# Expert-weight prefetch schedule around the start of the final-layer-norm stage of the MoE loop, within the shared `q8` pool

A Trainium2 kernel in Tile, reviewed for correctness before it was run.

## The reference

~~~python
import jax, jax.numpy as jnp
from jax import lax
import numpy as np
D_MODEL = 1024
BATCH = 1
SEQ = 1024
DEPTH = 1
HG_HEADS = 4
HG_DK = 128
HG_DV = 128
HG_CHUNK = 64
HG_QK_WIDTH = HG_HEADS * HG_DK
HG_V_WIDTH = HG_HEADS * HG_DV
ATT_Q_HEADS = 8
ATT_KV_HEADS = 2
ATT_GROUP = ATT_Q_HEADS // ATT_KV_HEADS
ATT_HEAD_DIM = 64
ATT_Q_WIDTH = ATT_Q_HEADS * ATT_HEAD_DIM
ATT_KV_WIDTH = ATT_KV_HEADS * ATT_HEAD_DIM
WINDOW = 128
ATT_BLOCK = 128
PROJ_SIZES = (HG_QK_WIDTH, HG_QK_WIDTH, HG_V_WIDTH, HG_V_WIDTH,
              ATT_Q_WIDTH, ATT_KV_WIDTH, ATT_KV_WIDTH, D_MODEL, D_MODEL)
PROJ_WIDTH = sum(PROJ_SIZES)
N_GROUPS = 4
EXPERTS_PER_GROUP = 8
N_EXPERTS = N_GROUPS * EXPERTS_PER_GROUP
TOP_K_IN_GROUP = 2
D_EXPERT = 512
MOE_BLOCK = 256
DN_ALPHA = (2.0 * DEPTH) ** 0.25
DN_BETA = (8.0 * DEPTH) ** -0.25
LN_EPS = 1e-5
RMS_EPS = 1e-6
NEG_INF = -1e30
kernel_name = "hybrid_hgrn2_swa_hiermoe_deepnorm"
def layer_norm(x, g, b):
    xf = x.astype(jnp.float32)
    mu = jnp.mean(xf, axis=-1, keepdims=True)
    var = jnp.mean(jnp.square(xf - mu), axis=-1, keepdims=True)
    return ((xf - mu) * lax.rsqrt(var + LN_EPS) * g.astype(jnp.float32) + b.astype(jnp.float32)).astype(x.dtype)
def hgrn2(q, f_logit, inp, g, lb, norm_w):
    B, S, _ = q.shape
    nc = S // HG_CHUNK
    f32 = jnp.float32
    qf = jax.nn.silu(q.astype(f32))
    f = lb + (1.0 - lb) * jax.nn.sigmoid(f_logit.astype(f32))
    logf = jnp.log(f)
    k = 1.0 - f
    def to_chunks(t, d):
        return t.reshape(B, nc, HG_CHUNK, HG_HEADS, d).transpose(1, 0, 3, 2, 4)
    qc = to_chunks(qf, HG_DK)
    kc = to_chunks(k, HG_DK)
    lc = to_chunks(logf, HG_DK)
    vc = to_chunks(inp.astype(f32), HG_DV)
    tri = jnp.tril(jnp.ones((HG_CHUNK, HG_CHUNK), dtype=bool))
    def step(state, xs):
        qb, kb, vb, lb_c = xs
        b = jnp.cumsum(lb_c, axis=2)
        o_inter = jnp.einsum('bhtk,bhkv->bhtv', qb * jnp.exp(b), state)
        diff = b[:, :, :, None, :] - b[:, :, None, :, :]
        decay = jnp.exp(jnp.where(tri[:, :, None], diff, -jnp.inf))
        scores = jnp.einsum('bhtk,bhtsk,bhsk->bhts', qb, decay, kb)
        o_intra = jnp.einsum('bhts,bhsv->bhtv', scores, vb)
        b_last = b[:, :, -1:, :]
        new_state = (jnp.exp(b_last[:, :, 0, :])[..., None] * state
                     + jnp.einsum('bhsk,bhsv->bhkv', kb * jnp.exp(b_last - b), vb))
        return new_state, o_inter + o_intra
    s0 = jnp.zeros((B, HG_HEADS, HG_DK, HG_DV), f32)
    _, o = lax.scan(step, s0, (qc, kc, vc, lc))
    o = o.transpose(1, 0, 3, 2, 4).reshape(B, S, HG_HEADS, HG_DV)
    o = o * lax.rsqrt(jnp.mean(jnp.square(o), axis=-1, keepdims=True) + RMS_EPS) * norm_w.astype(f32)
    o = o * jax.nn.silu(g.astype(f32).reshape(B, S, HG_HEADS, HG_DV))
    return o.reshape(B, S, HG_V_WIDTH).astype(q.dtype)
def sliding_window_attention(q, k, v, sinks):
    B, S, _ = q.shape
    nb = S // ATT_BLOCK
    f32 = jnp.float32
    qb = q.reshape(B, nb, ATT_BLOCK, ATT_KV_HEADS, ATT_GROUP, ATT_HEAD_DIM)
    pad = ((0, 0), (ATT_BLOCK, 0), (0, 0))
    kp = jnp.pad(k, pad).reshape(B, nb + 1, ATT_BLOCK, ATT_KV_HEADS, ATT_HEAD_DIM)
    vp = jnp.pad(v, pad).reshape(B, nb + 1, ATT_BLOCK, ATT_KV_HEADS, ATT_HEAD_DIM)
    kb = jnp.concatenate([kp[:, :-1], kp[:, 1:]], axis=2)
    vb = jnp.concatenate([vp[:, :-1], vp[:, 1:]], axis=2)
    scale = ATT_HEAD_DIM ** -0.5
    scores = jnp.einsum('bnqhgd,bnkhd->bnhgqk', qb, kb).astype(f32) * scale
    dist = (jnp.arange(ATT_BLOCK)[:, None] + ATT_BLOCK - jnp.arange(2 * ATT_BLOCK)[None, :])
    key_pos = jnp.arange(nb)[:, None] * ATT_BLOCK - ATT_BLOCK + jnp.arange(2 * ATT_BLOCK)[None, :]
    valid = ((dist >= 0) & (dist < WINDOW))[None] & (key_pos >= 0)[:, None, :]
    slopes = jnp.exp2(-8.0 * (jnp.arange(ATT_Q_HEADS, dtype=f32) + 1.0) / ATT_Q_HEADS)
    alibi = slopes.reshape(ATT_KV_HEADS, ATT_GROUP, 1, 1) * dist.astype(f32)
    logits = jnp.where(valid[None, :, None, None], scores - alibi, NEG_INF)
    sink_col = jnp.broadcast_to(sinks.astype(f32).reshape(ATT_KV_HEADS, ATT_GROUP, 1, 1),
                                logits.shape[:-1] + (1,))
    probs = jax.nn.softmax(jnp.concatenate([logits, sink_col], axis=-1), axis=-1)[..., :-1]
    out = jnp.einsum('bnhgqk,bnkhd->bnqhgd', probs.astype(v.dtype), vb)
    return out.reshape(B, S, ATT_Q_WIDTH)
def hierarchical_moe(x, w_rg, b_rg, w_re, b_re, w_gate, w_up, w_down):
    B, S, D = x.shape
    T = B * S
    A = T * TOP_K_IN_GROUP
    P = A + N_EXPERTS * MOE_BLOCK
    NB = P // MOE_BLOCK
    f32 = jnp.float32
    xt = x.reshape(T, D)
    glog = (xt @ w_rg + b_rg).astype(f32)
    gprob = jax.nn.softmax(glog, axis=-1)
    gval, gsel = lax.top_k(glog, 1)
    gw = jnp.take_along_axis(gprob, gsel, axis=-1)
    elog = (xt @ w_re + b_re).astype(f32).reshape(T, N_GROUPS, EXPERTS_PER_GROUP)
    elog_sel = jnp.take_along_axis(elog, gsel[:, :, None], axis=1)[:, 0]
    top_v, top_i = lax.top_k(elog_sel, TOP_K_IN_GROUP)
    weights = gw * jax.nn.softmax(top_v, axis=-1)
    expert_id = (gsel * EXPERTS_PER_GROUP + top_i).astype(jnp.int32)
    flat_e = expert_id.reshape(-1)
    flat_tok = jnp.repeat(jnp.arange(T, dtype=jnp.int32), TOP_K_IN_GROUP)
    flat_w = weights.reshape(-1)
    order = jnp.argsort(flat_e)
    se = flat_e[order]
    counts = jnp.bincount(flat_e, length=N_EXPERTS)
    padded = ((counts + MOE_BLOCK - 1) // MOE_BLOCK) * MOE_BLOCK
    start = jnp.cumsum(counts) - counts
    pend = jnp.cumsum(padded)
    pstart = pend - padded
    dest = pstart[se] + (jnp.arange(A) - start[se])
    slot_tok = jnp.zeros((P,), jnp.int32).at[dest].set(flat_tok[order])
    slot_w = jnp.zeros((P,), f32).at[dest].set(flat_w[order])
    block_expert = jnp.clip(jnp.searchsorted(pend, jnp.arange(NB) * MOE_BLOCK, side='right'),
                            0, N_EXPERTS - 1)
    xbuf = xt[slot_tok].reshape(NB, MOE_BLOCK, D)
    def expert_block(args):
        xb, e = args
        h = jax.nn.silu(xb @ w_gate[e]) * (xb @ w_up[e])
        return h @ w_down[e]
    ybuf = lax.map(expert_block, (xbuf, block_expert)).reshape(P, D)
    y = jnp.zeros((T, D), x.dtype).at[slot_tok].add(ybuf * slot_w[:, None].astype(x.dtype))
    return y.reshape(B, S, D)
def setup_inputs(seed: int = 0) -> dict:
    key = jax.random.key(seed)
    ks = jax.random.split(key, 20)
    n = jax.random.normal
    f32 = jnp.float32
    L = DEPTH
    return {
        "x": n(ks[0], (BATCH, SEQ, D_MODEL), f32),
        "lb_logits": 0.1 * n(ks[1], (DEPTH + 1, HG_QK_WIDTH), f32),
        "w_in": n(ks[2], (L, D_MODEL, PROJ_WIDTH), f32) * D_MODEL ** -0.5,
        "hg_norm_w": 1.0 + 0.02 * n(ks[3], (L, HG_DV), f32),
        "sinks": 0.5 * n(ks[4], (L, ATT_Q_HEADS), f32),
        "w_branch_a": n(ks[5], (L, HG_V_WIDTH, D_MODEL), f32) * HG_V_WIDTH ** -0.5,
        "w_branch_b": n(ks[6], (L, ATT_Q_WIDTH, D_MODEL), f32) * ATT_Q_WIDTH ** -0.5,
        "w_out": n(ks[7], (L, D_MODEL, D_MODEL), f32) * (D_MODEL ** -0.5 * DN_BETA),
        "ln1_g": 1.0 + 0.02 * n(ks[8], (L, D_MODEL), f32),
        "ln1_b": 0.02 * n(ks[9], (L, D_MODEL), f32),
        "router_group_w": n(ks[10], (L, D_MODEL, N_GROUPS), f32) * D_MODEL ** -0.5,
        "router_group_b": 0.01 * n(ks[11], (L, N_GROUPS), f32),
        "router_expert_w": n(ks[12], (L, D_MODEL, N_EXPERTS), f32) * D_MODEL ** -0.5,
        "router_expert_b": 0.01 * n(ks[13], (L, N_EXPERTS), f32),
        "w_exp_gate": n(ks[14], (L, N_EXPERTS, D_MODEL, D_EXPERT), f32) * D_MODEL ** -0.5,
        "w_exp_up": n(ks[15], (L, N_EXPERTS, D_MODEL, D_EXPERT), f32) * D_MODEL ** -0.5,
        "w_exp_down": n(ks[16], (L, N_EXPERTS, D_EXPERT, D_MODEL), f32) * (D_EXPERT ** -0.5 * DN_BETA),
        "ln2_g": 1.0 + 0.02 * n(ks[17], (L, D_MODEL), f32),
        "ln2_b": 0.02 * n(ks[18], (L, D_MODEL), f32),
    }
def reference(x, lb_logits, w_in, hg_norm_w, sinks, w_branch_a, w_branch_b, w_out,
              ln1_g, ln1_b, router_group_w, router_group_b, router_expert_w, router_expert_b,
              w_exp_gate, w_exp_up, w_exp_down, ln2_g, ln2_b):
    split_idx = list(np.cumsum(PROJ_SIZES)[:-1])
    lb_all = jnp.cumsum(jax.nn.softmax(lb_logits.astype(jnp.float32), axis=0), axis=0)
    for l in range(DEPTH):
        proj = x @ w_in[l]
        hq, hf, hi, hg, aq, ak, av, ga, gb = jnp.split(proj, split_idx, axis=-1)
        y_a = hgrn2(hq, hf, hi, hg, lb_all[l], hg_norm_w[l]) @ w_branch_a[l]
        y_b = sliding_window_attention(aq, ak, av, sinks[l]) @ w_branch_b[l]
        merged = jax.nn.sigmoid(ga) * y_a + jax.nn.sigmoid(gb) * y_b
        x = layer_norm(DN_ALPHA * x + merged @ w_out[l], ln1_g[l], ln1_b[l])
        moe = hierarchical_moe(x, router_group_w[l], router_group_b[l], router_expert_w[l],
                               router_expert_b[l], w_exp_gate[l], w_exp_up[l], w_exp_down[l])
        x = layer_norm(DN_ALPHA * x + moe, ln2_g[l], ln2_b[l])
    return x
_drawn_inputs = setup_inputs
def setup_inputs(seed=0):
    import zlib
    import numpy as np
    out = dict(_drawn_inputs(seed))
    spreads = {}
    factors = {'lb_logits': 7.395,
     'hg_norm_w': 22.478,
     'sinks': 19.7,
     'router_group_b': 25.445,
     'router_expert_b': 5.706,
     'ln2_g': 8.265,
     'ln2_b': 8.349}
    for name, (base, spread) in spreads.items():
        noise = np.random.default_rng([zlib.crc32(name.encode()), seed]).standard_normal(out[name].shape)
        drawn = base * np.exp(spread * noise) if base else spread * noise
        out[name] = __import__('jax').numpy.asarray(drawn.astype(out[name].dtype))
    for name, factor in factors.items():
        out[name] = (out[name] * factor).astype(out[name].dtype)
    return out
~~~

## The kernel before

This version deadlocked:

~~~text
DeadlockException: Deadlock detected!
Tile hl_12923 (needed by I-12924, InstTensorCopy from kernel.py::90) is waiting for a slot of tag 'q8' of pool 'base' (bufs=18); all of that tag's slots are held by er_12574, er_12607, er_12641, er_12672, er_12692, er_12829, er_12855, er_12857, er_12886, er_12888, er_12915, er_12917, z_12831, z_12843, z_12859, z_12874, zf_12890, zf_12919.
If the tiles on a line above must be live at the same time, raise bufs= for their tag or give some of them another tag.
  line 1292, in kernel: with tile.TileContext(nc) as tc:
~~~

Parts that the change does not touch are left out, as marked.

~~~python
import numpy as np
import concourse.bass as bass
import concourse.tile as tile
from concourse import mybir
F32 = mybir.dt.float32
F32R = mybir.dt.float32r
I32 = mybir.dt.int32
AF = mybir.ActivationFunctionType
ALU = mybir.AluOpType
AX = mybir.AxisListType
PSUM = bass.MemoryType.PSUM
DRAM = bass.MemoryType.DRAM
T = 1024
D = 1024
NE = 32
ALPHA = 2.0 ** 0.25
LN_EPS = 1e-5
RMS_EPS = 1e-6
NEG = -1e30
FAR = 2048.0
LAST = (7, 15, 23, 31)
ORDER = tuple(e for e in range(NE) if e not in LAST) + LAST
RUNS = [slice(b, b + 32) for b in range(0, 128, 32)]
LEVELS = (64, 32, 16, 8, 4, 2, 1)
def constants():
# ... lines 26 to 33 left out
    parts["slot"] = np.tile(np.arange(128)[None, :], (128, 1))
    parts["low"] = np.tile(np.arange(32)[None, :] - 64, (128, 1))
    parts["group"] = np.tile(np.arange(32)[None, :] // 8 - 64, (128, 1))
# ... lines 37 to 49 left out
CONST, WHERE = constants()
NCORE = WHERE["tok"][1]
class Builder:
    S2 = {"ob", "as", "aph", "apl", "ach", "acl", "oT", "hq", "hk", "hl", "hv", "hg", "hkd", "hkT", "hqb", "hst", "hE", "hS", "hsq", "ho",
          "rxT", "rlT", "hh", "hth", "htl"}
    NQ = 18
    NX = 9
    NRAW = 14
    LA = 3
# ... lines 59 to 61 left out
    def tile(self, shape, dt, tag, bufs, name=None):
        name = name or tag
        if tag in self.S2:
            tag, bufs = "s2", self.n2
# ... lines 66 to 68 left out
        return pool.tile(list(shape), dt, name=name, tag=tag, bufs=bufs)
    def q8(self, shape, dt=F32, name="q8"):
        return self.tile(shape, dt, "q8", self.NQ, name)
# ... lines 72 to 79 left out
    def shaped(t, shape):
        if len(shape) == 2:
            return t
        names = "abc"[:len(shape) - 1]
        return t.rearrange("p (%s) -> p %s" % (" ".join(names), " ".join(names)), **{n: k for n, k in zip(names, shape[1:])})
    def st2(self, shape=(128, 512)):
        return self.tile(shape, F32, "st2", 4)
    def bank(self, tag, shape=(128, 512)):
        return self.ps.tile(list(shape), F32, name=tag, tag=tag, bufs=self.banks[tag])
    def split(self, hi, lo, src, eng=None):
        self.nc.scalar.copy(hi, src)
        (eng or self.nc.vector).tensor_sub(lo, src, hi.bitcast(F32))
    def halved(self, src, eng=None):
        hi, lo = self.parts(src.shape)
# ... lines 94 to 111 left out
    WARM = {63: 11, 65: 5, 66: 14, 67: 5}
# ... lines 113 to 117 left out
    def x4(self, shape=(128, D), dt=F32, name="x4"):
        return self.tile(shape, dt, "x4", self.NX, name)
    def setup(self):
        nc, a = self.nc, self.a
        nc.scalar.preload_act_table_set("natural_log_exp_and_others")
        self.const = self.tile([128, NCORE], F32, "base", 1, "const")
        self.mhalf = self.tile([128, 8], F32, "base", 1, "mhalf")
        nc.vector.memset(self.mhalf, -0.5)
        dr = self.dr
        self.x1d = dr.tile([T, D], F32, name="x1d")
        self.zd = dr.tile([T, D], F32, name="zd")
        self.oad = dr.tile([4, 128, T], F32, name="oad")
        self.obd = dr.tile([4, 128, T], F32, name="obd")
        self.gated = dr.tile([16, 128, T], F32, name="gated")
        self.hq = dr.tile([128, 4, T], F32, name="hqd")
        self.hk = dr.tile([128, 4, T], F32, name="hkd")
        self.hl = dr.tile([128, 4, T], F32, name="hld")
        self.hv = dr.tile([T, 512], F32, name="hvd")
        self.hg = dr.tile([T, 512], F32, name="hgd")
        self.tab = dr.tile([128, 64], F32, name="tab")
    def setup_more(self):
# ... lines 139 to 141 left out
        self.alibi = self.tile([128, hi - lo], F32, "alibi", 1)
        nc.sync.dma_start(self.alibi, a["const"][:, lo:hi])
        self.sink = self.tile([128, 8], F32, "sink", 1)
        nc.sync.dma_start(self.sink, a["sinks"].partition_broadcast(128))
        self.negc = self.tile([128, 1], F32, "negc", 1)
# ... lines 147 to 198 left out
    def weave(main, filler, total, start=0.0):
        fed, t = 0.0, 0.0
        for i, fn in enumerate(main):
            while t is not None and fed < start + i * (total - start) / len(main):
                t = next(filler, None)
                fed += t or 0.0
            fn()
        while t is not None:
            t = next(filler, None)
    def att_proj(self):
# ... lines 209 to 223 left out
        def query(w, ch, half):
            for ct in range(2):
                keep(self.run(self.proj_T(w, ct, half)), ch, ct, half)
        def first():
            w, xs = [], self.split_x(0, x0)
            gens = [self.proj_T(w, ct, 0) for ct in range(2)]
# ... lines 230 to 238 left out
            return w
        w = first()
        for _ in self.split_x(1, x1):
            pass
# ... lines 243 to 248 left out
        self.av = self.tile([128, 8, 2, 2, 64], F32R, "av", 1)
        self.ksh = self.tile([128, 2, 2, 128], F32R, "ksh", 1)
        self.ksl = self.tile([128, 2, 2, 128], F32R, "ksl", 1)
# ... lines 252 to 266 left out
    def attention(self):
        nc = self.nc
        lo, hi = slice(0, 64), slice(64, 128)
        V = {}
        def prep(n):
            o = (n % 2) * 128
            q = self.aq[n // 2]
            qs = self.tile([128, 2, 4, 128], F32R, "aqs", 2)
# ... lines 275 to 286 left out
        def scores(n, g):
# ... lines 288 to 294 left out
            s = self.tile([128, 4, 128], F32, "as", 2)
# ... lines 296 to 301 left out
            else:
                nc.vector.copy_predicated(s, mask.to_broadcast([128, 4, 128]), self.negc[:, :, None].to_broadcast([128, 4, 128]))
            if g == 1 and n < 7:
                prep(n + 1)
            nc.vector.tensor_add(s, s, self.alibi[:, 512 * g:512 * g + 512].rearrange("p (h k) -> p h k", h=4))
            m = self.tile([128, 4], F32, "am", 2)
            nc.vector.tensor_reduce(m, s, axis=AX.X, op=ALU.max)
            nc.vector.tensor_tensor(m, m, self.sink[:, g::2], op=ALU.max)
            sk = self.tile([128, 4], F32, "ask", 2)
            nc.vector.tensor_sub(sk, self.sink[:, g::2], m)
            nm = self.tile([128, 4], F32, "anm", 2)
            nc.vector.tensor_scalar(nm, m, -1.0, None, op0=ALU.mult)
            nc.scalar.activation(sk, sk, AF.Exp)
            den = self.tile([128, 4], F32, "ad", 2)
# ... lines 316 to 321 left out
        def turn(n, g):
# ... lines 323 to 326 left out
            parts = [self.tile([128, 4, 128], F32R, nm, 2) for nm in ("aph", "apl")]
            self.split(*parts, pt)
            V["p", n, g] = [(n, parts)]
            if n:
                le, gt = (self.c(nm)[:, None, :].to_broadcast([128, 4, 128]) for nm in ("le", "gt"))
                own = [self.tile([128, 4, 128], F32R, nm, 2) for nm in ("ach", "acl")]
# ... lines 333 to 336 left out
        def values(n, g):
            o_ps = self.bank("pa", (128, 4, 128))
            todo = [(b, p) for b, parts in V.pop(("p", n, g)) for p in parts]
            for j in range(2):
                for k, (b, p) in enumerate(todo):
                    nc.tensor.matmul(o_ps[:, 2 * j:2 * j + 2], self.av[:, b, j], p[:, 2 * j:2 * j + 2],
                                     start=k == 0, stop=k == len(todo) - 1)
            if g == 0:
                V["o", n] = self.tile([128, 4, 128], F32, "oT", 3)
            o = V["o", n][hi if g else lo]
            low = self.tile([128, 4, 128], F32, "ob", 2)[lo]
# ... lines 348 to 359 left out
    def out_T(self, src, dst, n, tag):
# ... lines 361 to 364 left out
        t = self.tile([128, 4, 128], F32, "oT", 3)
# ... lines 366 to 369 left out
    def hg_consts(self):
        nc, a = self.nc, self.a
        l = self.tile([128, 2, 4], F32, "lbl", 1)
        nc.sync.dma_start(l, a["lb"].rearrange("n (h p) -> p n h", p=128))
        m = self.tile([128, 4], F32, "lbm", 1)
# ... lines 375 to 379 left out
        self.lb = self.tile([128, 4], F32, "lb", 1)
        self.om = self.tile([128, 4], F32, "om", 1)
        nc.vector.tensor_mul(self.lb, l[:, 0], m)
        nc.vector.tensor_scalar(self.om, self.lb, -1.0, 1.0, op0=ALU.mult, op1=ALU.add)
        self.nw = self.tile([128, 128], F32, "base", 1, "nw")
# ... lines 385 to 455 left out
    def hgrn(self):
        nc = self.nc
        mm = nc.tensor.matmul
        V = {}
        lo, hi = WHERE[f"lev{LEVELS[2]}"][0], WHERE["lev1"][1]
        lev = self.tile([128, hi - lo], F32, "lev", 1)
# ... lines 462 to 469 left out
        def load(n):
            t0 = slice(n * 128, n * 128 + 128)
            for nm, src in (("hl", self.hl[:, :, t0]), ("hk", self.hk[:, :, t0]), ("hq", self.hq[:, :, t0]),
                            ("hv", self.hv[t0].rearrange("p (h k) -> p h k", h=4)),
                            ("hg", self.hg[t0].rearrange("p (h k) -> p h k", h=4))):
                V[nm, n] = self.tile([128, 4, 128], F32, nm, 2)
# ... lines 476 to 479 left out
        def prep_diag(n):
            V["st", n] = self.tile([128, 4, 128], F32, "hst", 2)
# ... lines 482 to 533 left out
        def prep_decay(n):
            b = V["hl", n]
            kdT = self.tile([128, 4, 128], F32, "hkT", 1)
# ... lines 537 to 539 left out
            qb = self.tile([128, 4, 128], F32, "hqb", 1)
            nc.scalar.activation(qb, b, AF.Exp)
            ebl = self.tile([128, 4], F32, "hebl", 2)
# ... lines 543 to 545 left out
        def decay(n):
# ... lines 547 to 550 left out
            kd = self.tile([128, 4, 128], F32, "hkd", 1)
            nc.scalar.copy(kd, kp)
            V["kd", n] = kd
        def state(n):
# ... lines 555 to 558 left out
            S = self.tile([128, 4, 128], F32, "hS", 2)
# ... lines 560 to 566 left out
        def output(n):
# ... lines 568 to 573 left out
            sq = self.tile([128, 4, 128], F32, "hsq", 1)
            nc.scalar.activation(sq, op, AF.Square)
            ss = self.tile([128, 4], F32, "hss", 2)
            nc.vector.tensor_reduce(ss, sq, axis=AX.X, op=ALU.add)
            self.rsqrt(ss, 1.0 / 128, RMS_EPS)
            o = self.tile([128, 4, 128], F32, "ho", 2)
# ... lines 580 to 586 left out
        for n in range(8):
            at = 4 * n
            groups += [(at, lambda n=n: (prep_diag(n), prep_levels(n, (1, 2))), lambda n=n: levels(n, (1, 2))),
                       (at + 1, lambda n=n: prep_levels(n, (4, 8)), lambda n=n: levels(n, (4, 8))),
                       (at + 2, lambda n=n: (n < 7 and load(n + 1), prep_levels(n, (16, 32))), lambda n=n: levels(n, (16, 32))),
                       (at + 3, lambda n=n: (prep_levels(n, (64,)), prep_decay(n)), lambda n=n: (levels(n, (64,)), decay(n))),
                       (at + 4.5, none, lambda n=n: (output(n), state(n))),
# ... lines 594 to 599 left out
        def group(i):
            if i + ahead < len(groups):
                groups[i + ahead][1]()
            groups[i][2]()
        return [lambda i=i: group(i) for i in range(len(groups))]
    def rsqrt(self, ap, scale, eps):
        nc = self.nc
        nc.vector.tensor_scalar(ap, ap, scale, eps, op0=ALU.mult, op1=ALU.add)
        nc.gpsimd.tensor_tensor(ap, ap, self.mhalf[:, 0:ap.shape[1]], op=ALU.pow)
    def mixing_loads(self):
# ... lines 610 to 629 left out
        return load_wab, load_o, load_gates
    def at(self, b, fn, first=False):
        d = self.stages.setdefault(b, [])
        d.insert(0 if first else len(d), fn)
    def halves(self, dst, key, raw, eng=None):
        dst[key] = self.halved(raw, eng)
    def mixing_start(self):
        load_wab, load_o, load_gates = self.loads = self.mixing_loads()
        def first():
            for j in range(4):
                load_o(-2, 0, "ba"[j // 2], j % 2)
# ... lines 641 to 646 left out
        def third():
            for fn in self.stages.pop(-2):
                fn()
            load_wab(2, 1)
        return first, second, third
    def mixing(self):
        nc = self.nc
        g1, b1 = self.x4(name="ln1_g"), self.x4(name="ln1_b")
        self.wr = self.tile([128, 8, 36], F32, "wr", 1)
        self.br = self.tile([36, 1], F32, "br", 1)
# ... lines 657 to 664 left out
        self.rank = self.tile([128, 8, 2], F32, "rank", 1)
        self.eid = self.tile([128, 8, 2], F32, "eid", 1)
        self.wt = self.tile([128, 8, 2], F32, "wt", 1)
# ... lines 668 to 702 left out
        def project(b, i, c):
# ... lines 704 to 711 left out
            if c == 0:
                u[i] = self.x4(name="u"), self.tile([128, 2, 6], F32, "lst", 2)
# ... lines 714 to 739 left out
        for half in range(2):
            b0 = 16 * half
            for jt in range(8):
                main.append(lambda b, half=half, jt=jt: branch(half, jt))
                if half or jt > 2:
                    at(before, max(0, b0 + jt - 3), lambda b, jt=jt, when=b0 + jt - 1: load_wab(jt, when))
                if (half, jt) != (0, 0):
# ... lines 747 to 761 left out
        tick, gen = 0, None
        while tick < 2 * len(main) or stages or self.late_stages:
            post = None
            if tick < 2 * len(main):
                if tick % 2 == 0:
                    for fn in before.pop(tick // 2, []):
# ... lines 768 to 781 left out
            tick += 1
            if tick >= 2 * len(main) - 1:
                for _ in range(2 if tick < 2 * len(main) + 1 else 1):
                    self.fetch(True)
    def stats(self, st, eps):
        mv = self.tile([128, 2], F32, "lmv", 2)
# ... lines 788 to 799 left out
    def small(self, n, nm, bufs=1):
        return self.tile([128] + (list(n) if isinstance(n, tuple) else [n]), F32, "r" + nm, bufs)
    BATCHES = ((0, 1), (4, 5, 6, 10, 14)), ((2, 3), (4, 5, 6, 10, 14)), ((4, 5), (2, 3, 4, 6, 7)), ((6, 7), (1, 2, 2, 3, 4))
    def router(self, batch):
        nc, vec, t = self.nc, self.nc.vector, self.small
        V = {}
        low = self.c("low")
        n = len(batch)
        lT = self.tile([36, n, 128], F32, "rlT", 1)
        def turn(i, x1):
            V["xT", i] = []
            for j in range(2):
# ... lines 812 to 814 left out
                xT = self.tile([128, 4, 128], F32, "rxT", 2)
                nc.scalar.copy(xT, ps)
                V["xT", i].append(xT)
        def logits(i, _):
            lg = self.pa[0:36, 0:128]
            for j, xT in enumerate(V.pop(("xT", i))):
                for k in range(4):
                    nc.tensor.matmul(lg, self.wr[:, 4 * j + k], xT[:, k], start=j + k == 0, stop=j == 1 and k == 3)
            nc.scalar.activation(lT[:, i - batch[0]], lg, AF.Identity, bias=self.br)
        def first_max(vals, w, nm, ix):
# ... lines 825 to 896 left out
            V["t"] = at, pay
        def enter():
            at, pay = V["t"]
            for k in range(n):
                for j in range(2):
                    nc.tensor.matmul(self.table, at[:, k, j], pay[:, k, j].rearrange("p c e -> p (c e)"),
                                     start=batch[k] + j == 0, stop=batch[k] == 7 and j == 1)
        return turn, logits, choose, place, enter
    def slots(self):
        nc = self.nc
        self.xg = [self.x4(name=f"xg{i}") for i in range(2)]
        for t in self.xg:
            nc.gpsimd.memset(t, 0.0)
        self.gi = self.tile([128, 32], I32, "base", 1, "gi")
        self.tw = self.tile([128, 32], F32, "base", 1, "tw")
        nc.vector.tensor_scalar(self.gi, self.table[:, 0:32], FAR, None, op0=ALU.add)
        nc.vector.tensor_copy(self.tw, self.table[:, 32:64])
        for e in range(2):
            self.gather(e)
        self.V = {}
        for i in range(self.LA):
            self.halve(i)
        cn = self.pa[:, 416:448]
        nc.tensor.matmul(cn, self.c("ones"), self.asum, start=True, stop=True)
        mx = self.tile([128, 1], F32, "cmx", 1)
        nc.vector.tensor_reduce(mx, cn, axis=AX.X, op=ALU.max)
        self.most = self.tile([128, 1], I32, "base", 1, "cmi")
        nc.vector.tensor_copy(self.most, mx)
        self.warm(20)
    def column(self, t, e):
        x = ORDER[e]
        return t[:, x:x + 1]
    def gather(self, e):
        if e < NE:
            self.gather_rows(self.xg[e % 2], self.x1d, e)
    def gather_rows(self, to, rows, e):
        self.nc.gpsimd.indirect_dma_start(to, None, rows, bass.IndirectOffsetOnAxis(ap=self.column(self.gi, e), axis=0),
                                          bounds_check=T - 1, oob_is_err=False)
    def accumulate(self, idx, y):
        self.nc.gpsimd.indirect_dma_start(self.zd, bass.IndirectOffsetOnAxis(ap=idx, axis=0), y, None,
                                          bounds_check=T - 1, oob_is_err=False, compute_op=ALU.add)
    def first_pieces(self):
        self.pieces = []
        def gu(e):
            self.pieces.extend((e, m, kp) for m in ("w_g", "w_u") for kp in range(4))
        def d(e):
            self.pieces.extend((e, "w_d", k) for k in range(4))
        gu(0)
        for e in range(NE - 1):
            gu(e + 1)
            d(e)
        d(NE - 1)
        self.raws, self.fetched = {}, []
    def whole(self, e, m):
        return e == NE - 1
    def fetch(self, first=False):
        n = len(self.fetched)
        if 2 * n >= len(self.pieces) or first and n >= self.NRAW:
            return
        e, m, k = self.pieces[2 * n]
        r = self.q8([128, 2, D] if m == "w_d" else [128, 4, 512], name="er")
        ins = self.nc.sync.dma_start(r, self.a[m][ORDER[e], k // 2])
        if n >= self.DEEP:
            self.after(ins, self.fetched[n - self.DEEP])
        self.fetched.append(ins)
        self.raws[n] = r
    DEEP = 4
    def after(self, ins, other, why="order"):
        D_ = mybir.DependencyInfo(mybir.DependencyClass.Sync, mybir.DependencyReason.DATA)
        self.tc.add_manual_dep(getattr(ins, "ins", ins), getattr(other, "ins", other).name, D_, reason=why)
    def turn_x(self, e):
        nc = self.nc
        if e >= NE:
            return
        x = self.xg[e % 2]
        pss = []
        for j in range(2):
            ps = self.bank("pb", (128, 4, 128))
            for k in range(4):
                nc.tensor.transpose(ps[:, k], x[:, (4 * j + k) * 128:(4 * j + k + 1) * 128], self.c("ident"))
            pss.append(ps)
        def post():
            whole = self.whole(e, "w_g")
            xh = self.x4([128, 8, 128], F32 if whole else F32R, "xh")
            xl = None if whole else self.x4([128, 8, 128], F32R, "xl")
            for j, ps in enumerate(pss):
                if whole:
                    nc.scalar.copy(xh[:, 4 * j:4 * j + 4], ps)
                else:
                    self.split(xh[:, 4 * j:4 * j + 4], xl[:, 4 * j:4 * j + 4], ps)
            self.V["x", e] = xh, xl
            self.gather(e + 2)
        return post
    def turn_h(self, e):
        nc = self.nc
        hh = self.V.pop(("h", e))
        ps = self.bank("pb", (128, 4, 128))
        for k in range(4):
            nc.tensor.transpose(ps[:, k], hh[:, k * 128:k * 128 + 128], self.c("ident"))
        def post():
            if self.whole(e, "w_d"):
                th, tl = self.tile([128, 4, 128], F32, "hth", 2), None
                nc.scalar.copy(th, ps)
            else:
                th = self.tile([128, 4, 128], F32R, "hth", 2)
                tl = self.tile([128, 4, 128], F32R, "htl", 2)
                self.split(th, tl, ps)
            self.V["hT", e] = th, tl
        return post
    def product(self, out, xh, xl, h, l, start, stop):
        if l is None:
            self.nc.tensor.matmul(out, xh, h, start=start, stop=stop)
        else:
            self.mm3(out, xh, xl, h, l, start, stop)
    def piece(self, e, m, k):
        nc = self.nc
        part = lambda t, *i: None if t is None else t[(slice(None),) + i]
        if m == "w_d":
            th, tl = self.V["hT", e]
            if k == 0:
                self.V["d", e] = self.bank("mm"), self.bank("mm")
            if e == NE - 1:
                if k < 3:
                    return None
                todo = [(c, j) for c in range(2) for j in range(4)]
            else:
                todo = [(c, k) for c in range(2)]
            for c, j in todo:
                h, l = self.V["w", e, m, j]
                cs = slice(512 * c, 512 * c + 512)
                self.product(self.V["d", e][c], th[:, j], part(tl, j), h[:, 0, cs], part(l, 0, cs), j == 0, j == 3)
            return (lambda: self.result(e)) if k == 3 else None
        h, l = self.V.pop(("w", e, m, k))
        if k == 0:
            self.V[m, e] = self.bank("mm")
        ps = self.V[m, e]
        xh, xl = self.V["x", e]
        for i in range(2):
            self.product(ps, xh[:, 2 * k + i], part(xl, 2 * k + i), h[:, i], part(l, i), k + i == 0, k == 3 and i == 1)
        if k < 3:
            return None
        def post():
            if m == "w_g":
                hh = self.tile([128, 512], F32, "hh", 2)
                nc.scalar.activation(hh, ps, AF.Silu)
                self.V["h", e] = hh
            else:
                hh = self.V["h", e]
                nc.vector.tensor_mul(hh, hh, ps)
        return post
    def result(self, e):
        nc = self.nc
        pss = self.V.pop(("d", e))
        tw = self.column(self.tw, e)
        if e >= NE - len(LAST):
            self.finish(e, pss, tw)
            return
        y = self.x4(name="y")
        for j, ps in enumerate(pss):
            nc.scalar.activation(y[:, j * 512:j * 512 + 512], ps, AF.Copy, scale=tw)
        self.accumulate(self.column(self.gi, e), y)
    def halve(self, i):
        if i >= len(self.pieces):
            return
        raw = self.raws[i // 2]
        n = raw.shape[1] // 2
        raw = raw[:, n * (i % 2):n * (i % 2) + n]
        self.V[("w",) + self.pieces[i]] = (raw, None) if self.whole(*self.pieces[i][:2]) else self.halved(raw)
    def step(self, at, fn, urgent=False):
        fns = self.steps.setdefault(int(at), [])
        fns.insert(0 if urgent else len(fns), fn)
    def moe(self):
        n = len(self.pieces)
        post = self.turn_x(0)
        self.warm(6)
        post()
        self.steps = {}
        def turn(i, fn):
            post = fn()
            self.step(i + 1, post)
        at = {p: i for i, p in enumerate(self.pieces)}
        turns = {3: [lambda: self.turn_x(1)]}
        for e in range(NE):
            g = at[e, "w_u", 3] + 4
            turns.setdefault(g, []).append(lambda e=e: self.turn_h(e))
            if e + 2 < NE:
                turns.setdefault(at[e, "w_d", 1], []).append(lambda e=e: self.turn_x(e + 2))
        first = at[NE - len(LAST) - 1, "w_d", 3]
        self.final(first)
        for i in range(n):
            self.now = i
            todo = [lambda: self.halve(i + self.LA)]
            todo[i <= first and 1:0] = self.steps.pop(i, [])
            for fn in todo:
                fn()
            for fn in turns.pop(i, []):
                turn(i, fn)
            post = self.piece(*self.pieces[i])
            if post:
                self.step(i + 1 + (i < n - 4), post, i > first)
            if i % 2 and (i > first + 1 or 2 * len(self.fetched) < first + 20):
                for _ in range(1 if i < first + 4 else 2):
                    self.fetch()
        while self.steps:
            self.now = min(self.steps)
            for fn in self.steps.pop(self.now):
                fn()
    def final(self, first):
        nc = self.nc
        self.zs, self.zf, self.stores = [], {}, []
        def constants():
            self.g2 = self.bcast("ln2_g", "x4")
            self.b2 = self.bcast("ln2_b", "x4")
        def load(i):
            z = self.q4([128, D], ("z", i // 2))
            nc.gpsimd.dma_start(z, self.zd[i * 128:i * 128 + 128, :])
            self.zs.append(z)
        def rows(e):
            self.zf[e] = self.q4([128, D], ("zf", e // 2))
            self.gather_rows(self.zf[e], self.zd, e)
        def sums(i):
            s = self.tile([128, 1], F32, "fs", 3)
            nc.scalar.activation(self.x4(name="w"), self.zs[i], AF.Copy, accum_out=s)
            return s
        def store(i):
            self.stores.append(nc.sync.dma_start(self.a["out"][i * 128:i * 128 + 128, :], self.zs[i]))
        self.step(first - 1, constants)
        for i in range(8):
            self.step(first + 3 + i // 2, lambda i=i: load(i))
            self.step(first + 17 + 2.4 * i, lambda i=i: self.step(self.now + 1, lambda s=sums(i): self.norm2(self.zs[i], s, lambda: store(i))))
        for j in range(len(LAST)):
            self.step(first + 7 + j, lambda j=j: rows(NE - len(LAST) + j))
        self.stored = int(first + 17 + 2.4 * 7) + 6
    def norm2(self, z, s, then):
        nc, vec = self.nc, self.nc.vector
        m, v = self.tile([128, 1], F32, "fm", 4), self.tile([128, 1], F32, "fv", 4)
        if s.shape[1] == 2:
            vec.tensor_scalar(m, s[:, 0:1], s[:, 1:2], -1.0 / D, op0=ALU.add, op1=ALU.mult)
        else:
            vec.tensor_scalar(m, s, -1.0 / D, None, op0=ALU.mult)
        def square():
            nc.scalar.activation(self.x4(name="w"), z, AF.Square, bias=m, accum_out=v)
        def gain():
            self.rsqrt(v, 1.0 / D, LN_EPS / ALPHA ** 2)
            vec.scalar_tensor_tensor(z, z, m, self.g2, op0=ALU.add, op1=ALU.mult)
        def shift():
            vec.scalar_tensor_tensor(z, z, v, self.b2, op0=ALU.mult, op1=ALU.add)
            then()
        for n, fn in ((1, square), (2, gain), (4, shift)):
            self.step(self.now + n, fn)
    def finish(self, e, pss, tw):
        nc = self.nc
        z, s = self.zf[e], self.tile([128, 2], F32, "fs2", 3)
        for j, ps in enumerate(pss):
            c = slice(j * 512, j * 512 + 512)
            nc.vector.scalar_tensor_tensor(z[:, c], ps, tw, z[:, c], op0=ALU.mult, op1=ALU.add, accum_out=s[:, j:j + 1])
        def write():
            ins = nc.gpsimd.indirect_dma_start(self.a["out"], bass.IndirectOffsetOnAxis(ap=self.column(self.gi, e), axis=0), z, None,
                                               bounds_check=T - 1, oob_is_err=False)
            for other in self.stores:
                self.after(ins, other)
        self.norm2(z, s, lambda: self.step(max(self.stored, self.now), write) if self.now < self.stored else write())
    def overflow(self):
        tc, nc = self.tc, self.nc
        rv = nc.values_load(self.most[0:1, 0:1], min_val=0, max_val=T, skip_runtime_bounds_check_because="counts of T tokens")
        with tc.If(rv > 128):
            with tc.For_i(128, rv, 128):
                self.next_places()
                with tc.For_i(0, NE, 1) as e:
                    self.more(e)
    def next_places(self):
        nc, vec = self.nc, self.nc.vector
        vec.tensor_scalar(self.rank, self.rank, -128.0, None, op0=ALU.add)
        tab = self.bank("tb", (128, 64))
        for i in range(8):
            for j in range(2):
                oh = self.small(32, "ooh")
                vec.tensor_scalar(oh, self.c("low"), self.eid[:, i, j:j + 1], None, op0=ALU.is_equal)
                pay = self.small((2, 32), "opay")
                vec.tensor_scalar(pay[:, 0], oh, self.c("tok")[:, i:i + 1], None, op0=ALU.mult)
                vec.tensor_scalar(pay[:, 1], oh, self.wt[:, i, j:j + 1], None, op0=ALU.mult)
                at = self.small(128, "oat", 1)
                vec.tensor_scalar(at, self.c("slot"), self.rank[:, i, j:j + 1], None, op0=ALU.is_equal)
                nc.tensor.matmul(tab, at, pay.rearrange("p c e -> p (c e)"), start=i + j == 0, stop=i == 7 and j == 1)
        out = self.small(64, "otab", 1)
        vec.tensor_scalar(out[:, 0:32], tab[:, 0:32], FAR, None, op0=ALU.add)
        vec.tensor_copy(out[:, 32:64], tab[:, 32:64])
        nc.sync.dma_start(self.tab, out)
    def more(self, e):
        nc = self.nc
        tb = self.tile([128, 2, 1], F32, "otb", 1)
        nc.sync.dma_start(tb, self.tab.rearrange("p (c e) -> p c e", c=2)[:, :, bass.ds(e, 1)])
        ix = self.tile([128, 1], I32, "oix", 1)
        nc.vector.tensor_copy(ix, tb[:, 0])
        x = self.x4()
        nc.vector.memset(x, 0.0)
        nc.gpsimd.indirect_dma_start(x, None, self.x1d, bass.IndirectOffsetOnAxis(ap=ix, axis=0),
                                     bounds_check=T - 1, oob_is_err=False)
        xT = self.x4([128, 8, 128])
        for j in range(2):
            ps = self.bank("pb", (128, 4, 128))
            for k in range(4):
                nc.tensor.transpose(ps[:, k], x[:, (4 * j + k) * 128:(4 * j + k + 1) * 128], self.c("ident"))
            nc.scalar.copy(xT[:, 4 * j:4 * j + 4], ps)
        out = []
        for nm in ("w_g", "w_u"):
            ps = self.bank("mm")
            for k in range(8):
                w = self.st2()
                nc.sync.dma_start(w, self.a[nm][bass.ds(e, 1), k // 4].rearrange("o p i c -> (o p) i c")[:, k % 4])
                nc.tensor.matmul(ps, xT[:, k], w, start=k == 0, stop=k == 7)
            out.append(ps)
        hh = self.tile([128, 512], F32, "hh", 2)
        nc.scalar.activation(hh, out[0], AF.Silu)
        nc.vector.tensor_mul(hh, hh, out[1])
        ps = self.bank("pb", (128, 4, 128))
        for k in range(4):
            nc.tensor.transpose(ps[:, k], hh[:, k * 128:k * 128 + 128], self.c("ident"))
        hT = self.tile([128, 4, 128], F32, "rxT", 2)
        nc.scalar.copy(hT, ps)
        y = self.x4()
        for j in range(2):
            ps = self.bank("mm")
            for k in range(4):
                w = self.st2()
                wv = self.a["w_d"][bass.ds(e, 1), k // 2].rearrange("o p i c -> (o p) i c")
                nc.sync.dma_start(w, wv[:, k % 2, j * 512:j * 512 + 512])
                nc.tensor.matmul(ps, hT[:, k], w, start=k == 0, stop=k == 3)
            nc.scalar.activation(y[:, j * 512:j * 512 + 512], ps, AF.Copy, scale=tb[:, 1])
        self.accumulate(ix, y)
    def build(self):
        pool = self.tc.tile_pool
        with pool(name="base", bufs=1) as self.base, pool(name="dr", bufs=1, space=DRAM) as self.dr:
            self.setup()
            self.n2 = 13
            self.banks = {"mm": 3, "sc": 1, "pa": 3}
            with pool(name="sb1", bufs=1, reuse_waits="tile") as self.sb, \
                    pool(name="ps1", bufs=1, space=PSUM, reuse_waits="tile") as self.ps, self.pe_order():
                self.att_proj()
                self.hg_consts()
                stream = self.stream()
                self.weave(self.attention(), stream, 164)
            self.n2 = 24
            self.banks = {"mm": 3, "pb": 5}
            with pool(name="sb2", bufs=1, reuse_waits="tile") as self.sb, \
                    pool(name="ps2", bufs=1, space=PSUM, reuse_waits="tile") as self.ps, self.pe_order():
                groups = self.hgrn()
                for n, fn in zip((8, 6, 4), self.mixing_start()):
                    groups.insert(len(groups) - n, fn)
                self.weave(groups, stream, 164, 8)
            self.n2 = 4
            with pool(name="sb3", bufs=1, reuse_waits="tile") as self.sb:
                self.banks = {"mm": 4, "pa": 1, "tb": 1, "pb": 2}
                with pool(name="ps3", bufs=1, space=PSUM, reuse_waits="tile") as self.ps:
                    with self.all_order():
                        self.mixing()
                        self.slots()
                    self.overflow()
                self.banks = {"mm": 4, "pb": 4}
                with pool(name="ps4", bufs=1, space=PSUM, reuse_waits="tile") as self.ps, self.all_order():
                    self.moe()
def blocks(w):
    n = 2048 // w.shape[2]
    return np.ascontiguousarray(w.reshape(NE, 2, n, 128, w.shape[2]).transpose(0, 1, 3, 2, 4))
def arrays(inputs):
    f = {k: np.ascontiguousarray(v) for k, v in inputs.items()}
    return {
        "x": f["x"].reshape(T, D),
        "xt": np.ascontiguousarray(f["x"].reshape(2, 512, 4, 2, 128).transpose(0, 2, 4, 3, 1)),
        "lb": f["lb_logits"],
        "w_in": np.ascontiguousarray(f["w_in"][0].reshape(2, 4, 128, 19, 256).transpose(3, 0, 2, 1, 4)),
        "norm_w": f["hg_norm_w"][0],
        "sinks": f["sinks"][0],
        "w_a": f["w_branch_a"][0],
        "w_b": f["w_branch_b"][0],
        "w_out": f["w_out"][0],
        "ln1_g": f["ln1_g"][0],
        "ln1_b": f["ln1_b"][0],
        "w_r": np.concatenate([f["router_group_w"][0], f["router_expert_w"][0]], axis=1),
        "b_r": np.concatenate([f["router_group_b"][0], f["router_expert_b"][0]]),
        "w_g": blocks(f["w_exp_gate"][0]),
        "w_u": blocks(f["w_exp_up"][0]),
        "w_d": blocks(f["w_exp_down"][0]),
        "ln2_g": f["ln2_g"][0],
        "ln2_b": f["ln2_b"][0],
        "const": CONST,
    }
def kernel(**inputs):
    import concourse.bacc as bacc
    from concourse.bass_utils import run_bass_kernel_spmd as run
    nc = bacc.Bacc("TRN2", target_bir_lowering=False, num_devices=1)
    arr = arrays(inputs)
    aps = {k: nc.dram_tensor(k, v.shape, F32, kind="ExternalInput").ap() for k, v in arr.items()}
    out = nc.dram_tensor("out", (1, T, D), F32, kind="ExternalOutput").ap()
    aps["out"] = out.rearrange("b t d -> (b t) d")
    with tile.TileContext(nc) as tc:
        Builder(tc, aps).build()
    return run(nc, [arr], core_ids=[0]).results[0]["out"]
~~~

## The change

The MoE loop streams expert weights through `q8` tiles and holds its prefetch back near piece `first`, so that the same pool can also hold the `z` and `zf` rows of the last layer norm. The change moves the point where early fetching pauses from `first + 20` to `first + 26`. More weights of the last experts are then already on chip when the row loads begin. The work after the pause keeps its pace.

~~~diff
--- before.py
+++ after.py
@@ -1093,9 +1093,9 @@
                 turn(i, fn)
             post = self.piece(*self.pieces[i])
             if post:
                 self.step(i + 1 + (i < n - 4), post, i > first)
-            if i % 2 and (i > first + 1 or 2 * len(self.fetched) < first + 20):
+            if i % 2 and (i > first + 1 or 2 * len(self.fetched) < first + 26):
                 for _ in range(1 if i < first + 4 else 2):
                     self.fetch()
         while self.steps:
             self.now = min(self.steps)
~~~

## The check

The check is the build for the chip, then a run in the instruction-level simulator with its race detector on. The run must end, and the outputs must be finite and agree with the reference within bounds. The ways it can end:

A. it passes
B. a data race: two accesses to the same memory (SBUF, PSUM or DRAM) that nothing orders, a PSUM bank conflict among them
C. a semaphore race: a wait that different increments can meet, or an increment or clear that is not ordered with a wait and can change what the wait sees
D. deadlock or hang: instructions wait on each other for ever, whether the build finds the cycle, the simulator stops, or the run times out
E. NaN or inf turns up in an output or on the way
F. wrong values: finite, but they differ from the reference by more than the check allows
G. a read of memory that was never written or still holds another tile's data, or an access out of bounds
H. the build refuses the kernel: no space, an operand or instruction that the hardware rules do not allow, or a check of the builder such as low-precision accumulation
I. the chip stops the program with an error

## The review, before the run

The change touches no arithmetic, only when `fetch()` allocates `er` tiles. The main risk is therefore the `q8` tag with `NQ = 18`, which `er`, the split tiles (`hl`), `z` and `zf` share.

**Indices.** `gu(0)` takes pieces 0..7. Block `e` then puts `gu(e+1)` at 8+12e and `d(e)` at 16+12e, which gives 384 pieces and 192 raws. `first = at[27, "w_d", 3]` is 343. Raw r holds pieces 2r and 2r+1. Raws 184..187 and 190..191 belong to the last expert; `whole` sends them straight to the matmul, so they stay until piece 368 or later.

**Old schedule against the report.** `NRAW = 14` raws are fetched before the loop, then one per odd `i`.
- The old limit, `2 * len(self.fetched) < 363`, stops at 182 raws (i = 335).
- Fetching resumes with one at 345 and two each at 347, 349 and 351, reaching 189.
- At i = 352, `halve(355)` still needs raw 177. Raws 177..188 are 12 `er`, with 4 `z` slots (two rows each) and 2 `zf` slots: exactly the 18 holders reported.
- No `hl` is in that list, so the PE had already drained the earlier split tiles. The model fits the message.

**New schedule.** The limit is now 369.
- 184 raws still permit a fetch (368 < 369), so the count reaches 185 at i = 341.
- After the pause it is 186 at 345, 188 at 347, 190 at 349 and 192 at 351.
- From 341 to 351 the new schedule is up to three raws ahead. Nothing after the pause slows it, and no tile is released earlier.

**Slots, step by step.** Steps run before `halve` once i > first.
- i = 347: two `z` slots. `halve(350)` sees raws 175..185 (11), then two fetches bring `er` to 13.
- i = 348: third `z` slot. 13 + 3 = 16, which leaves room for `hl`.
- i = 349: raw 175 is free after `halve(351)`, so 12 `er` + 4 `z` = 16, and `halve(352)` fits. The two fetches bring raws 188 and 189: 14 + 4 = 18. The last one fits only if every split tile has drained.
- i = 350: `rows(28)` needs the first `zf` slot, and none is left. `halve(353)`, which would finish raw 176, comes later in tag order and needs a slot itself.

**Can anything release a slot there?**
- The `z` tiles wait for `sums` at `first + 17` = 360 and for the stores after that.
- Raws 177..183, 188 and 189 wait for later `halve` calls. Raws 184..187 wait for pieces 368..375.
- Running PE work ahead can free only `hl` tiles, and those are already counted as zero.
- Letting `hl` go before `zf` would not help, since no slot is free for it either.

If the `zf` tiles were ignored, i = 352 would still need raws 177..191 (15) plus 4 `z`, which is 19.

**Checked and found safe.**
- Steady state before the pause: 13 `er` plus four split tiles is 17 of 18, unchanged.
- `mm` banks at piece 352: `d(27)` and `w_g(29)` are released by then, so the two `d(28)` banks fit beside `w_u(29)`.
- DMA order: `self.after(ins, self.fetched[n - self.DEEP])` still points at an earlier fetch, so it forms no cycle by itself.
- Raw indexing, shapes and dtypes: `halve` still reads `self.raws[i // 2]` after its fetch, and no operand changes.
- Numerics, `bounds_check`, output ordering through `self.stores` and the overflow path are untouched.
- Capacity: the pool size is unchanged, so no new space refusal arises.

The place that deserves the least trust is the fetch condition with `first + 26`, taken together with the two fetches per odd step from i = 347. The report asked for fewer live raws beside `z` and `zf`, and this gives more. The build should stop again over `q8`, probably at a `zf` tile.

Chances: A 2%, B 0.5%, C 0.5%, D 95%, E 0.3%, F 0.7%, G 0.4%, H 0.5%, I 0.1%.

Forecast: D.

## The result

The version deadlocked.

~~~text
DeadlockException: Deadlock detected!
Tile zf_12896 (needed by I-12899, InstDMACopy from kernel.py::933) is waiting for a slot of tag 'q8' of pool 'base' (bufs=18); all of that tag's slots are held by er_12554, er_12574, er_12607, er_12641, er_12672, er_12692, er_12715, er_12735, er_12768, er_12835, er_12861, er_12863, er_12892, er_12894, z_12837, z_12849, z_12865, z_12880.
If the tiles on a line above must be live at the same time, raise bufs= for their tag or give some of them another tag.
  line 1292, in kernel: with tile.TileContext(nc) as tc:
~~~

## The repair

A later version passed the same check. Against the failing version:

~~~diff
--- before.py
+++ after.py
@@ -1076,49 +1076,54 @@
             self.step(i + 1, post)
         at = {p: i for i, p in enumerate(self.pieces)}
         turns = {3: [lambda: self.turn_x(1)]}
         for e in range(NE):
             g = at[e, "w_u", 3] + 4
             turns.setdefault(g, []).append(lambda e=e: self.turn_h(e))
             if e + 2 < NE:
                 turns.setdefault(at[e, "w_d", 1], []).append(lambda e=e: self.turn_x(e + 2))
         first = at[NE - len(LAST) - 1, "w_d", 3]
+        self.late = []
         self.final(first)
         for i in range(n):
             self.now = i
             todo = [lambda: self.halve(i + self.LA)]
             todo[i <= first and 1:0] = self.steps.pop(i, [])
             for fn in todo:
                 fn()
             for fn in turns.pop(i, []):
                 turn(i, fn)
             post = self.piece(*self.pieces[i])
             if post:
                 self.step(i + 1 + (i < n - 4), post, i > first)
-            if i % 2 and (i > first + 1 or 2 * len(self.fetched) < first + 26):
+            if i % 2:
                 for _ in range(1 if i < first + 4 else 2):
-                    self.fetch()
+                    if i > first + 6 or 2 * len(self.fetched) < first + 24:
+                        if len(self.fetched) + len(self.late) < (i + self.LA) // 2 + self.NQ - 1:
+                            self.fetch()
         while self.steps:
             self.now = min(self.steps)
             for fn in self.steps.pop(self.now):
                 fn()
     def final(self, first):
         nc = self.nc
         self.zs, self.zf, self.stores = [], {}, []
         def constants():
             self.g2 = self.bcast("ln2_g", "x4")
             self.b2 = self.bcast("ln2_b", "x4")
         def load(i):
             z = self.q4([128, D], ("z", i // 2))
+            self.late += [i] * (1 - i % 2)
             nc.gpsimd.dma_start(z, self.zd[i * 128:i * 128 + 128, :])
             self.zs.append(z)
         def rows(e):
             self.zf[e] = self.q4([128, D], ("zf", e // 2))
+            self.late += [e] * (1 - e % 2)
             self.gather_rows(self.zf[e], self.zd, e)
         def sums(i):
             s = self.tile([128, 1], F32, "fs", 3)
             nc.scalar.activation(self.x4(name="w"), self.zs[i], AF.Copy, accum_out=s)
             return s
         def store(i):
             self.stores.append(nc.sync.dma_start(self.a["out"][i * 128:i * 128 + 128, :], self.zs[i]))
         self.step(first - 1, constants)
         for i in range(8):
~~~

## Which parts matter

Each of these was run through the same check:

- only the part of the repair at lines 1085 to 1085 (from `self.final(first)`) of the failing version: deadlocked, as before
- the repair without its part at lines 1097 to 1099 (from `if i % 2 and (i > first + 1 or 2 * len(self.fetched) < first + 26):`) of the failing version: deadlocked, as before
- the repair without its part at lines 1112 to 1112 (from `nc.gpsimd.dma_start(z, self.zd[i * 128:i * 128 + 128, :])`) of the failing version: deadlocked ("DeadlockException: Deadlock detected! / Tile hl_13023 (needed by I-13024, InstTensorCopy from kernel.py::90) is waiting for a slot of tag 'q8' of pool 'base' (bufs=18); all of that tag's slots are held by er_12672, er_12692, er_12715, er_12735, er_12909, er_12911, er_12951, er_12953, er_12984, er_12986, er_13017, er_13019, z_12833, z_12845, z_12857, z_12872, zf_12884, zf_12913. / If the tiles on a line above must be live at the same time, raise bufs= for their tag or give some of them another tag.")
- the repair without its part at lines 1116 to 1116 (from `self.gather_rows(self.zf[e], self.zd, e)`) of the failing version: deadlocked ("DeadlockException: Deadlock detected! / Tile hl_13023 (needed by I-13024, InstTensorCopy from kernel.py::90) is waiting for a slot of tag 'q8' of pool 'base' (bufs=18); all of that tag's slots are held by er_12672, er_12692, er_12715, er_12735, er_12909, er_12911, er_12951, er_12953, er_12984, er_12986, er_13017, er_13019, z_12833, z_12845, z_12857, z_12872, zf_12884, zf_12913. / If the tiles on a line above must be live at the same time, raise bufs= for their tag or give some of them another tag.")

## Why

**The fault.** The raw weights (`er`), split tiles (`hl`) and the rows `z` and `zf` all take slots of tag `q8`, which has `NQ = 18`. The line `if i % 2 and (i > first + 1 or 2 * len(self.fetched) < first + 26):` limits how many raws have been fetched, never how many slots are held. After `first + 1` it has no limit at all. From `first + 4` it fetches two raws per odd trip, while `halve` finishes only one.

**Arithmetic.** `first` is 343. The early limit of 369 lets the count reach 185 at i = 341. It is then 186 at 345, 188 at 347 and 190 at 349. By the end of trip 349, `halve(352)` has run. It reads only the first half of raw 176, so raws 176..189 are live: 14 `er`. `load` has taken one `z` slot in each of trips 346..349: 4 `z`. That is 18.

Trip 350 begins with `rows(28)`, since steps precede `halve` once `i > first`. It writes the first `zf`.

The message's holders agree in number and order:
- The first nine `er` are raws 176..184.
- `er_12835` is the single fetch of trip 345.
- `er_12861`/`er_12863` and `er_12892`/`er_12894` are the pairs of 347 and 349.
- The four `z` numbers fall between these in the places that trips 346..349 give.

**Who waits for whom.** In code order come the 14 raws and 4 `z`, then `zf` (trip 350), then `halve(353)`, the last reader of raw 176. The `z` rows are next read by `sums`, from trip 360, and then by their stores.

`zf` waits for a slot. The nearest release is raw 176, whose remaining reader writes an `hl` of the same tag. That `hl` comes after `zf` in tag order and has no slot either. No `hl` is among the holders, so matmuls on split tiles already written can free nothing more. The matmuls that read raws 184..187 directly are those of pieces 368..375, later in code order than that `hl`.

**Against the version before.** With `first + 20`, the count was three lower here. Both `zf` got slots, and the stop came at an `hl` with 12 `er`, 4 `z` and 2 `zf`. The change only brought the stop forward.

**The repair.** Two tests replace the line.
- The guard `len(self.fetched) + len(self.late) < (i + self.LA) // 2 + self.NQ - 1` keeps live raws plus counted row slots at 17 or fewer after each fetch. One slot stays for a split tile.
- The gate `i > first + 6 or 2 * len(self.fetched) < first + 24` stops at 184 raws from trip 339 and resumes at 351. At trip 350, 8 `er` and 4 `z` leave room for `zf`.

The two `self.late +=` lines feed the guard, one entry per slot. `self.late = []` only creates the list.

**The runs decide the counting.** Without the edit at 1097 to 1099 it deadlocks as before, and `self.late = []` alone changes nothing. Without either `self.late +=` line, the guard lets the count reach 192 at trip 357. Raws 180..191 plus 4 `z` and 2 `zf` then make 18, and `halve(361)` finds no slot. That is the reported list of 12 `er`, 4 `z` and 2 `zf`, identical in both runs. It also shows that the gate's constants do not suffice when only part of the row slots is counted.

The guard with the old gate was not run. By count it would allow 189 raws at trip 349, giving 13 `er` and 4 `z`. The next `zf` would take the last slot and `halve(353)` would starve, so the gate appears necessary.

The repair cures the fault: it bounds live slots and leaves the check alone. Not settled: whether other constants for the gate would also pass, and what the left-out bodies of `q4`, `parts` and `all_order` contain.

## On a chip

No program reaches the chip, because the deadlock over slots stops the build inside `with tile.TileContext(nc) as tc:`. The objection is still a real one: the code's own order of uses has no solution with 18 slots. The Trainium skill's page "Debugging Trainium Hangs" lists an unsatisfiable set of dependencies or semaphore waits as a cause of hangs, so forcing this order onto a chip would be expected to hang (not run).

## The review in hindsight

The review was right in the letter, the trip and the tile. The deciding step was counting live slots per trip: "The two fetches bring raws 188 and 189: 14 + 4 = 18", followed by "`rows(28)` needs the first `zf` slot, and none is left."

It first reproduced the earlier report's 12 `er`, 4 `z` and 2 `zf` with the same model, which tested the model before it was used on the change. It then closed the way out by asking what could release a slot, and noted that `halve(353)` "comes later in tag order and needs a slot itself". The tool's list of 14 `er` and 4 `z` is exactly that count.

One loose phrase did not matter: the new schedule's lead over the old one starts to build at trip 337 and is a full three raws from trip 341.

## What to carry to other kernels

When a prefetch shares a tag with other tiles, check its limit against the slots held at each point, not just against how many loads have been issued. Count every kind of tile in the tag, and leave room for the next ones in code order: leaving out either `z` or `zf` from the count was enough to deadlock again. When a change only moves such a limit, recount the held slots trip by trip, starting with the holder list of the last deadlock message. If most of the list is prefetched tiles, a higher limit with nothing else changed frees no slot and may bring the stop forward, as it did here.
